# A change to a kernel

A Trainium2 kernel in Tile. Each change is traced through the code before it is run; then its result is given, and at the end why.

## The inputs

From the reference program:

~~~python
D_MODEL = 1024
BATCH = 1
SEQ = 1024
DEPTH = 1
DEC_BATCH = 8
DEC_SEQ = 1
PAST_LEN = 8192
PAGE_SIZE = 128
GLA_HEADS = 4
GLA_DK = D_MODEL // 2 // GLA_HEADS
GLA_DV = D_MODEL // GLA_HEADS
GLA_KEY_WIDTH = GLA_HEADS * GLA_DK
GLA_VAL_WIDTH = GLA_HEADS * GLA_DV
GATE_RANK = 16
GATE_TAU = 16.0
CHUNK = 64
POOL_WINDOWS = (2, 4, 8, 16)
POOL_GROUPS = 4
POOL_WIDTH = D_MODEL
POOL_GROUP_DIM = POOL_WIDTH // POOL_GROUPS
POOL_HIST = max(POOL_WINDOWS) - 1
N_MEM = 256
XA_HEADS = 4
XA_HEAD_DIM = D_MODEL // XA_HEADS
XA_WIDTH = XA_HEADS * XA_HEAD_DIM
N_BRANCH = 3
BRANCH_WIDTH = D_MODEL
EPS = 1e-6
SPLITS = (GLA_KEY_WIDTH, GLA_KEY_WIDTH, GLA_VAL_WIDTH, GLA_VAL_WIDTH, GATE_RANK,
          POOL_WIDTH, POOL_WIDTH, XA_WIDTH, XA_WIDTH, N_BRANCH * D_MODEL)
N_IN = sum(SPLITS)
kernel_name = 'gla_pool_xattn_hybrid_step'
_drawn_inputs = setup_inputs
def setup_inputs(seed: int = 0) -> dict:
    key = jax.random.key(seed)
    ks = jax.random.split(key, 24)
    f32 = jnp.float32
    nrm = lambda kk, shape, scale: jax.random.normal(kk, shape, f32) * scale
    return {
        'x_prompt': nrm(ks[0], (BATCH, SEQ, D_MODEL), 1.0),
        'x_sample': nrm(ks[1], (DEC_BATCH, DEC_SEQ, D_MODEL), 1.0),
        'mem_prompt': nrm(ks[2], (BATCH, N_MEM, D_MODEL), 1.0),
        'cache_mem_k': nrm(ks[3], (DEPTH, DEC_BATCH, N_MEM, XA_HEADS, XA_HEAD_DIM), 1.0),
        'cache_mem_v': nrm(ks[4], (DEPTH, DEC_BATCH, N_MEM, XA_HEADS, XA_HEAD_DIM), 1.0),
        'state_gla': nrm(ks[5], (DEPTH, DEC_BATCH, GLA_HEADS, GLA_DK, GLA_DV), 1.0),
        'state_pool': nrm(ks[6], (DEPTH, DEC_BATCH, POOL_HIST, POOL_WIDTH), 1.0),
        'w_in': nrm(ks[7], (DEPTH, D_MODEL, N_IN), D_MODEL ** -0.5),
        'w_a2': nrm(ks[8], (DEPTH, GATE_RANK, GLA_KEY_WIDTH), GATE_RANK ** -0.5),
        'b_a': nrm(ks[9], (DEPTH, GLA_KEY_WIDTH), 0.1),
        'gla_gain': 1.0 + nrm(ks[10], (DEPTH, GLA_VAL_WIDTH), 0.1),
        'pool_w': nrm(ks[11], (DEPTH, POOL_GROUPS, POOL_GROUP_DIM, POOL_GROUP_DIM), POOL_GROUP_DIM ** -0.5),
        'pool_scale': 1.0 + nrm(ks[12], (DEPTH, POOL_WIDTH), 0.1),
        'w_mk': nrm(ks[13], (DEPTH, D_MODEL, XA_WIDTH), D_MODEL ** -0.5),
        'w_mv': nrm(ks[14], (DEPTH, D_MODEL, XA_WIDTH), D_MODEL ** -0.5),
        'w_branch': nrm(ks[15], (DEPTH, N_BRANCH, BRANCH_WIDTH, D_MODEL), BRANCH_WIDTH ** -0.5),
        'w_out': nrm(ks[16], (DEPTH, D_MODEL, D_MODEL), D_MODEL ** -0.5),
        'norm_gain': 1.0 + nrm(ks[17], (DEPTH, D_MODEL), 0.1),
        'final_gain': 1.0 + nrm(ks[18], (D_MODEL,), 0.1),
    }
def setup_inputs(seed=0):
    import zlib
    import numpy as np
    out = dict(_drawn_inputs(seed))
    spreads = {}
    factors = {}
    for name, (base, spread) in spreads.items():
        noise = np.random.default_rng([zlib.crc32(name.encode()), seed]).standard_normal(out[name].shape)
        drawn = base * np.exp(spread * noise) if base else spread * noise
        out[name] = __import__('jax').numpy.asarray(drawn.astype(out[name].dtype))
    for name, factor in factors.items():
        out[name] = (out[name] * factor).astype(out[name].dtype)
    return out
~~~

## The kernel

This version passes the check below. Parts that the changes do not touch are left out, as marked.

~~~python
import math
from contextlib import ExitStack
import concourse.bass as bass
import concourse.tile as tile
from concourse import mybir
from concourse.masks import make_identity
from concourse._compat import with_exitstack
F32 = mybir.dt.float32
F32R = mybir.dt.float32r
I32 = mybir.dt.int32
U8 = mybir.dt.uint8
BF16 = mybir.dt.bfloat16
AF = mybir.ActivationFunctionType
ALU = mybir.AluOpType
AX = mybir.AxisListType
P = 128
D = 1024
T = 1024
NS = 8
TT = T + NS
NK = D // P
NH = 4
DK = 128
DV = 256
NM = 256
EPS = 1e-6
TAU = 16.0
CH = ((0, 384), (384, 384), (768, 264))
HT = TT // 2
QT = HT // 2
CT = 256
GATE = 16
NE = 30
NR = 14
WORK_A, WORK_B = 493.0, 108.0
WINDOWS = (2, 4, 8, 16)
HIST = 15
O_Q, O_K, O_V, O_G, O_A, O_U, O_PG, O_XQ, O_XG, O_M = (
    0, 512, 1024, 2048, 3072, 3088, 4112, 5136, 6160, 7184)
EW = 1032
EXP_LN_SET = 6
@with_exitstack
def trunk_kernel(ctx: ExitStack, tc: tile.TileContext,
                 x_p, x_s, mem, ck, cv, st_gla, st_pool, w_in, w_a2, b_a, gla_gain,
                 pool_w, pool_scale, w_mk, w_mv, w_branch, w_out, norm_gain, final_gain,
                 y_p, y_s, o_mk, o_mv, o_gla_p, o_pool_p, o_gla_s, o_pool_s):
    nc = tc.nc
    x_p, x_s, mem = x_p[0], x_s[:, 0, :], mem[0]
    ck, cv, st_gla, st_pool = ck[0], cv[0], st_gla[0], st_pool[0]
    w_in, w_a2, b_a, gla_gain = w_in[0], w_a2[0], b_a[0], gla_gain[0]
    pool_w, pool_scale, w_mk, w_mv = pool_w[0], pool_scale[0], w_mk[0], w_mv[0]
    w_branch, w_out, norm_gain = w_branch[0], w_out[0], norm_gain[0]
    y_p, y_s = y_p[0], y_s[:, 0, :]
    o_mk, o_mv = (o[0, 0].rearrange("m h d -> m (h d)") for o in (o_mk, o_mv))
    o_gla_p, o_pool_p, o_gla_s, o_pool_s = o_gla_p[0, 0], o_pool_p[0, 0], o_gla_s[0], o_pool_s[0]
    nosync = mybir.DependencyInfo(mybir.DependencyClass.NoSync, mybir.DependencyReason.DATA)
    table = {"load": None, "others": [], "exps": [], "new": []}
    def exp_ln_table():
        load = nc.scalar.add_instruction(mybir.InstLoadActFuncSet(
            act_func_set_id=EXP_LN_SET, name=nc.get_next_instruction_name(), engine=nc.scalar.engine,
            ins=[], outs=[]))
        for i in table["others"]:
            tc.add_manual_dep(load.ins, i.ins.name, nosync, reason="table set")
        table["load"], table["others"] = load, []
    def act(out, x, func, **kw):
        i = nc.scalar.activation(out, x, func, **kw)
        if func in (AF.Sigmoid, AF.Silu):
            table["others"].append(i)
            for e in table["exps"]:
                tc.add_manual_dep(i.ins, e.ins.name, nosync, reason="table set")
        else:
            tc.add_manual_dep(i.ins, table["load"].ins.name, nosync, reason="table set")
            table["new"].append(i)
        return i
    def other_table():
        table["exps"], table["new"] = table["new"], []
    exp_ln_table()
    cp = ctx.enter_context(tc.tile_pool(name="cp", bufs=1))
    dr = ctx.enter_context(tc.tile_pool(name="dr", bufs=1, space=bass.MemoryType.DRAM))
    ep = ctx.enter_context(tc.tile_pool(name="ep", bufs=NE))
    wk = ctx.enter_context(tc.tile_pool(name="wk", bufs=1))
    ps = ctx.enter_context(tc.tile_pool(name="ps", bufs=1, space=bass.MemoryType.PSUM))
    ctx.enter_context(tc.manual_schedule(engines={nc.tensor.engine, nc.sync.engine}))
    def PX():
        return ps.tile([P, 512], F32, tag="px", name="px", bufs=6)
    def PZ():
        return ps.tile([P, 512], F32, tag="pz", name="pz", bufs=2)
    def shaped(t, shape):
        n = math.prod(shape)
        t = t[:, :n]
        if len(shape) == 2:
            t = t.rearrange("p (a b) -> p a b", a=shape[0])
        elif len(shape) == 3:
            t = t.rearrange("p (a b c) -> p a b c", a=shape[0], b=shape[1])
        return t
    def E(shape, dt=F32, name="e"):
        return shaped(ep.tile([P, EW], dt, tag="e", name=name), shape)
    def R(shape, dt=F32, name="r"):
        return shaped(wk.tile([P, 512], dt, tag="ring", name=name, bufs=NR), shape)
    def V(shape, dt=F32, name="v"):
        return shaped(wk.tile([P, 512], dt, tag="own", name=name, bufs=4), shape)
    def RAW(name):
        return wk.tile([P, 4, CT], F32, tag="raw", name=name, bufs=3)
    def W2(name, dt=F32R):
        return wk.tile([P, 4, P], dt, tag="w2", name=name, bufs=8)
    def Q(name):
        return wk.tile([P, QT], F32, tag="q", name=name, bufs=5)
    def tiny(w, name="t", bufs=8):
        return wk.tile([P, 16], F32, tag="t", name=name, bufs=bufs)[:, :w]
    ident = cp.tile([P, P], F32, name="ident")
    make_identity(nc, ident)
    nmask = cp.tile([P, P], U8, name="nmask")
    mkf = R([P], name="mkf")
    nc.gpsimd.memset(mkf, 1.0)
    nc.gpsimd.affine_select(out=mkf, in_=mkf, compare_op=ALU.is_ge, fill=0.0,
                            base=-1, pattern=[[-1, P]], channel_multiplier=1)
    nc.vector.tensor_copy(nmask, mkf)
    zeros = cp.tile([P, P], F32, name="zeros")
    nc.gpsimd.memset(zeros, 0.0)
    smask = cp.tile([P, CT], BF16, name="smask")
    nc.gpsimd.memset(smask, 1.0)
    nc.gpsimd.memset(smask.rearrange("p (c t) -> p c t", t=64)[:, :, 0:1], 0.0)
    epst = cp.tile([P, 4], F32, name="epst")
    nc.gpsimd.memset(epst[:, 1:2], 1.0)
    nc.gpsimd.memset(epst[:, 2:3], -0.5 * math.log(DK))
    one_c, lnq_c = epst[:, 1:2], epst[:, 2:3]
    vec = cp.tile([P, 32], F32, name="vec")
    rows = R([P], name="rows")
    nc.vector.memset(rows, 0.0)
    for n, src in ((0, norm_gain), (8, gla_gain), (16, pool_scale), (24, b_a)):
        nc.scalar.dma_start(out=rows[n:n + src.shape[0] // P], in_=src.rearrange("(k p) -> k p", p=P))
    def vectors():
        t = PZ()
        nc.tensor.transpose(t[:, :32], rows[:32], ident[:32, :32])
        nc.vector.tensor_copy(vec, t[:, :32])
    ngain, ggain, pscale, bav = vec[:, 0:8], vec[:, 8:16], vec[:, 16:24], vec[:, 24:28]
    rc = cp.tile([P, 4, 16], F32, name="rc")
    rci = tiny(16, "rci").bitcast(I32)
    nc.gpsimd.iota(rci, pattern=[[1, 16]], base=1, channel_multiplier=0)
    rcf = tiny(16, "rcf")
    nc.vector.tensor_copy(rcf, rci)
    for g, w in enumerate(WINDOWS):
        nc.vector.tensor_scalar(rc[:, g, :], rcf, float(w), None, op0=ALU.min)
    nc.vector.reciprocal(rc, rc)
    sel = cp.tile([P, 4, NS], F32, name="sel")
    nc.gpsimd.memset(sel, 1.0)
    for g, w in enumerate(WINDOWS):
        nc.gpsimd.affine_select(out=sel[:120, g, :], in_=sel[:120, g, :], compare_op=ALU.is_ge, fill=0.0,
                                base=-(HIST + 1 - w), pattern=[[-HIST, NS]], channel_multiplier=1)
        nc.gpsimd.affine_select(out=sel[:120, g, :], in_=sel[:120, g, :], compare_op=ALU.is_ge, fill=0.0,
                                base=HIST - 1, pattern=[[HIST, NS]], channel_multiplier=-1)
    pm = cp.tile([P, 2, NS, 32], F32, name="pm")
    nc.vector.memset(pm, 0.0)
    qm = pm[:, 0]
    w2 = cp.tile([P, 512], F32, name="w2")
    nc.vector.memset(w2, 0.0)
    ssq = cp.tile([P, 16], F32, name="ssq")
    nc.vector.memset(ssq, 1.0)
    smp = cp.tile([P, 33 * NS], F32, name="smp")
    brs = [cp.tile([P, NK, NS], F32, name=f"brs{n}") for n in range(3)]
    als = cp.tile([P, NS], F32, name="als")
    S_XQ, S_Q, S_K, S_V, S_U = 0, 8, 12, 16, 24
    def smp_of(j, n=1):
        return smp[:, NS * j:NS * (j + n)].rearrange("p (a b) -> p a b", a=n)
    def scratch(n, name, shape):
        return [dr.tile(list(shape), F32, name=f"{name}{i}") for i in range(n)]
    PAIR = (P, 4, HT)
    xq_scr, v_scr = scratch(NH, "xqs", (NS, 256)), scratch(NH, "vs", (NS, 256))
    acc_scr = [scratch(NK, f"acc{n}_", (P, TT)) for n in range(2)]
    mkv_scr = [scratch(NH, f"mkvs{o}", (P, 2, DV)) for o in range(2)]
    al_scr = scratch(2, "als", (P, HT))
    q_scr, k_scr, v_scr4 = (scratch(n, s, PAIR) for n, s in ((2, "qsc"), (2, "ksc"), (4, "vsc")))
    u_scr, xq_raw = (scratch(4, s, PAIR) for s in ("usc", "xqsc"))
# ... lines 174 to 176 left out
    last = {}
    def split(dst_hi, dst_lo, src, scale=None):
        if scale is None:
            last["hi"] = nc.scalar.activation(dst_hi, src, AF.Copy)
            last["lo"] = nc.vector.tensor_tensor(dst_lo, src, dst_hi.bitcast(F32), op=ALU.subtract)
        else:
            nc.scalar.activation(dst_hi, src, AF.Copy, scale=scale)
            nc.vector.scalar_tensor_tensor(dst_lo, src, scale, dst_hi.bitcast(F32), op0=ALU.mult, op1=ALU.subtract)
    def split_r(src, shape, name, scale=None):
        hi, lo = R(shape, F32R, name + "h"), R(shape, F32R, name + "l")
        split(hi, lo, src, scale)
        return hi, lo
    def split_in(x, shape, name, scale=None):
        hi, lo = R(shape, F32R, name + "h"), x.bitcast(F32R)
        split(hi, lo, x, scale)
        return hi, lo
    def mm3(out, lh, ll, rh, rl, start, stop, more=False):
        nc.tensor.matmul(out, lhsT=lh, rhs=rh, start=start, stop=False, skip_group_check=more)
        nc.tensor.matmul(out, lhsT=lh, rhs=rl, start=False, stop=False, skip_group_check=more)
        nc.tensor.matmul(out, lhsT=ll, rhs=rh, start=False, stop=stop, skip_group_check=more)
    def rstd_of(ssq, inv_n, parts=P):
        n = ssq.shape[-1]
        v = tiny(n, "rv")[:parts]
        r = tiny(n, "rr")[:parts]
        q = tiny(n, "rq")[:parts]
        nc.vector.tensor_scalar(v, ssq, inv_n, EPS, op0=ALU.mult, op1=ALU.add)
        act(r, v, AF.Ln)
        act(r, r, AF.Exp, scale=-0.5)
        nc.vector.tensor_tensor(q, r, r, op=ALU.mult)
        nc.vector.tensor_tensor(q, q, v, op=ALU.mult)
        nc.vector.tensor_scalar(q, q, -0.5, 1.5, op0=ALU.mult, op1=ALU.add)
        nc.vector.tensor_tensor(r, r, q, op=ALU.mult)
        return r
    xs_t = E([D], name="xs")[:NS]
    nc.sync.dma_start(out=xs_t, in_=x_s)
    x_t, memx = [], []
    def load_x(tb):
        x_t.append(E([D], name=f"x{tb}"))
        nc.sync.dma_start(out=x_t[tb], in_=x_p[tb * P:(tb + 1) * P, :])
    for tb in range(4):
        load_x(tb)
    wa = R([NK, 32], name="wa")
    nc.vector.memset(wa, 0.0)
    def small_loads():
        nc.sync.dma_start(out=wa[:, :, :GATE], in_=w_in[:, O_A:O_A + GATE].rearrange("(k p) n -> p k n", p=P))
        for j in range(4):
            nc.sync.dma_start(out=w2[32 * j:32 * j + GATE], in_=w_a2)
    ORDER = (2, 0, 1)
    class Pair:
        def __init__(self, src, dst, s0=None, gated=None):
            self.src, self.dst, self.s0, self.gated, self.raw = src, dst, s0, gated, [None, None]
        def load(self, i):
            raw = RAW("raw")
            nc.sync.dma_start(out=raw, in_=self.src.rearrange("(k p) n -> p k n", p=P)[:, 4 * i:4 * i + 4])
            self.raw[i] = raw
        def operands(self):
            lo, hi = self.raw
            a11, a12, a21, a22 = lo[:, :, :P], hi[:, :, :P], lo[:, :, P:], hi[:, :, P:]
            def of(x, y, op, s=None):
                s = wk.tile([P, 4, P], F32, tag="ws", name="ws", bufs=2) if s is None else s
                nc.vector.tensor_tensor(s, x, y, op=op)
                return s
            def parts(src, name):
                h, l = W2(name + "h"), W2(name + "l")
                split(h, l, src)
                return h, l
            yield parts(a11, "a11")
            yield parts(a12, "a12")
            s1 = of(a21, a22, ALU.add)
            s2 = of(s1, a11, ALU.subtract)
            yield parts(s2, "s2")
            yield parts(s1, "s1")
            yield parts(of(a11, a21, ALU.subtract), "s3")
            yield parts(of(a12, s2, ALU.subtract, s2), "s4")
            yield parts(a22, "a22")
    def cols_of(off):
        return w_in[:, off:off + 2 * P]
    pairs = []
    for off, dst, s0, n in ((O_XQ, xq_raw, S_XQ, 4), (O_Q, q_scr, S_Q, 2), (O_K, k_scr, S_K, 2),
                            (O_V, v_scr4, S_V, 4), (O_U, u_scr, S_U, 4)):
        pairs += [Pair(cols_of(off + 2 * P * j), dst[j], s0=s0 + 2 * j) for j in range(n)]
    for n in ORDER:
        pairs += [Pair(cols_of(O_M + n * D + 2 * P * j), m_scr[n][j]) for j in range(4)]
    for n, off in ((2, O_XG), (0, O_G), (1, O_PG)):
        pairs += [Pair(cols_of(off + 2 * P * j), br_scr[n][j], gated=(n, j)) for j in range(4)]
    NPAIR = len(pairs)
    seq = [(0, 0)]
    for i in range(NPAIR):
        seq += [(i, j) for j in range(1, 5)]
        if i + 1 < NPAIR:
            seq.append((i + 1, 0))
        seq += [(i, 5), (i, 6)]
    RIGHT = ("11", "21", "t2", "t1", "t3", "22", "t4")
    AHEAD = 3
    left, prep = {}, {"n": 0}
    def prepare(n):
        while prep["n"] < min(n + 1, len(seq)):
            i, j = seq[prep["n"]]
            p = pairs[i]
            if j == 0:
                p.gen = p.operands()
            left[i, j] = next(p.gen)
            if (i, j) == (0, 1):
                pairs[1].load(0)
            if j == 4 and i + 1 < NPAIR:
                pairs[i + 1].load(1)
            elif j == 6 and i + 2 < NPAIR:
                pairs[i + 2].load(0)
            prep["n"] += 1
    for i in range(2):
        pairs[0].load(i)
    for tb in range(4, 8):
        load_x(tb)
    small_loads()
    for a in range(2):
        memx.append(E([D], name=f"memx{a}"))
        nc.sync.dma_start(out=memx[a], in_=mem[a * P:(a + 1) * P, :])
    memT = []
    def mem_transposed():
        for k2 in range(NK // 2):
            t = PZ()
            for j in range(2):
                for a in range(2):
                    k = 2 * k2 + j
                    nc.tensor.transpose(t[:, j * NM + a * P: j * NM + (a + 1) * P], memx[a][:, k * P:(k + 1) * P], ident)
            memT.append(R([2, NM], name="memT"))
            nc.vector.tensor_copy(memT[k2].rearrange("p j m -> p (j m)"), t)
    def mem_weights(n):
        h, o = divmod(n, 2)
        raw = [R([2, DV], name="wm") for _ in range(4)]
        for i in range(4):
            nc.sync.dma_start(out=raw[i], in_=(w_mk, w_mv)[o][i * 256:(i + 1) * 256, h * DV:(h + 1) * DV]
                              .rearrange("(k p) n -> p k n", p=P))
        return raw
# ... lines 311 to 327 left out
    def norm_rows(ts, cols):
        for j, x in enumerate(ts):
            m = x.shape[0]
            jk = E([D], name="junk")
            nc.scalar.activation(jk[:m], x, AF.Square, accum_out=ssq[:m, cols + j:cols + j + 1])
        r = rstd_of(ssq[:, cols:cols + len(ts)], 1.0 / D)
        for j, x in enumerate(ts):
            m = x.shape[0]
            if j % 2:
                nc.scalar.activation(x, x, AF.Copy, scale=r[:m, j:j + 1])
            else:
                nc.vector.tensor_scalar(x, x, r[:m, j:j + 1], None, op0=ALU.mult)
# ... lines 340 to 352 left out
    def sample_columns(ts, i, h):
        tv = ts.rearrange("p (k b) -> p k b", b=NS)
        for k2 in range(4):
            nc.vector.tensor_tensor(h[k2][:, :, 512:HT], tv[:, 2 * k2:2 * k2 + 2, 4 * i:4 * i + 4],
                                    ngain[:, 2 * k2:2 * k2 + 2, None].to_broadcast([P, 2, 4]), op=ALU.mult)
# ... lines 358 to 371 left out
    def operand(name, k, src):
        hi, lo = (E([2, HT], F32R, name=f"o{name}{k}{j}") for j in range(2))
        split(hi, lo, src)
        ops.setdefault(name, []).append((hi, lo))
    def product(acc, n, start):
        i, j = seq[n]
        lh, ll = left[i, j]
        for c in range(2):
            for k in range(4):
                hi, lo = ops[RIGHT[j]][k // 2]
                rh, rl = (x[:, k % 2, c * QT:(c + 1) * QT] for x in (hi, lo))
                mm3(acc[c][:, :QT], lh[:, k, :], ll[:, k, :], rh, rl, start and k == 0, k == 3, not start)
            yield c
# ... lines 385 to 387 left out
        def saved(acc, c, name):
            r = Q(name)
            nc.scalar.activation(r, acc[c][:, :QT], AF.Copy)
            return r
        def piece(t, h, c):
            return t[:, h, c * QT:(c + 1) * QT]
        def diagonal(x, e):
            if e == 0:
                return x[:, 0:16].rearrange("p (a b) -> p a b", b=4)[:, 0:4:3]
            return x[:, 4:12].rearrange("p (a b) -> p a b", b=4)
# ... lines 398 to 410 left out
        def gate(t, h):
            if p.gated:
                act(t[:, h], t[:, h], AF.Silu)
        def mixed(e):
            if p.gated:
                n, g = p.gated
                for i in range(2):
                    ch, hf = divmod((0, 3, 1, 2)[2 * e + i], 2)
                    p.mix[e].append(loaded(mix_scr[n][g][:, ch, 512 * hf:512 * hf + 512], [512], "mix"))
# ... lines 420 to 469 left out
    def chunk_of(scr, c):
        return scr[:, c // 2:4:2, (c % 2) * CT:(c % 2 + 1) * CT]
    def mix_chunk(n, h, c):
        return mix_scr[n][h][:, :, c * CT:(c + 1) * CT]
    def loaded(src, shape, name, alloc=None):
        t = (alloc or R)(shape, name=name)
        nc.sync.dma_start(out=t, in_=src)
        return t
    def column0(t, d):
        return t.rearrange("p (i d j r) -> p i d j r", i=2, d=2, j=4)[:, :, d, :, 0]
    def perm8(ap):
        return ap.rearrange("p (i j) -> p i j", i=2)
    cross = {}
    def cross_load(h):
        cross["raw", h] = [loaded(mkv_scr[o][h], [2, DV], "mkv") for o in range(2)]
    def cross_memory(h):
        mk, mv = cross["raw", h]
        t = PZ()
        for i in range(2):
            for a in range(2):
                nc.tensor.transpose(t[:, i * NM + a * P:i * NM + (a + 1) * P], mk[:, a, i * P:(i + 1) * P], ident)
        cross["mk", h] = split_r(t.rearrange("p (i m) -> p i m", i=2), [2, NM], "mkT")
        cross["mv", h] = split_in(mv, [2, DV], "mvs")
    def cross_fetch(h, c):
        cross["xq", h, c] = loaded(chunk_of(xq_raw[h], c), [2, CT], "xq")
    def cross_queries(h, c):
        cross["q", h, c] = split_in(cross["xq", h, c], [2, CT], "xqs", 1.0 / 16.0)
# ... lines 497 to 514 left out
    def cross_weights(h, c):
        p = cross["p", h, c]
        t = PZ()
        for a in range(2):
            for j in range(2):
                nc.tensor.transpose(t[:, (2 * a + j) * P:(2 * a + j + 1) * P], p[:, j, a * P:(a + 1) * P], ident)
        cross["pT", h, c] = split_r(t.rearrange("p (a t) -> p a t", a=2), [2, CT], "pT")
    def cross_values(h, c):
        ph, pl_ = cross["pT", h, c]
        vh, vl = cross["mv", h]
        g = R([2, CT], name="xo")
        t = PZ()
        for i in range(2):
            cs = slice(i * P, (i + 1) * P)
            for a in range(2):
                mm3(t[:, i * CT:(i + 1) * CT], vh[:, a, cs], vl[:, a, cs], ph[:, a], pl_[:, a], a == 0, a == 1)
        nc.scalar.activation(g, t.rearrange("p (i t) -> p i t", i=2), AF.Copy)
        nc.gpsimd.dma_start(out=mix_chunk(2, h, c), in_=g)
    def cross_rows(h):
        xs = tiny(16, "xs").rearrange("p (i b) -> p i b", i=2)
        nc.vector.tensor_scalar(xs, smp_of(S_XQ + 2 * h, 2), 1.0 / 16.0, None, op0=ALU.mult)
        t = PZ()
        for i in range(2):
            nc.tensor.transpose(t[:NS, i * P:(i + 1) * P], xs[:, i], ident)
        qn = R([DV], name="qn")
        nc.scalar.activation(qn[:NS], t[:NS, :DV], AF.Copy)
        nc.gpsimd.dma_start(out=xq_scr[h], in_=qn[:NS])
    def cross_sample(h):
# ... lines 543 to 547 left out
        sc = wk.tile([P, 16], F32, tag="sc", name="sc", bufs=2)
        def fetch(b2):
            kc = [loaded(ck[2 * b2 + bb, :, h, :].rearrange("(a p) d -> p a d", p=P), [2, DV], "kc", V) for bb in range(2)]
            qb = V([2, DV], name="qb")
            nc.sync.dma_start(out=qb, in_=xq_scr[h][2 * b2:2 * b2 + 2].partition_broadcast(P))
            return kc, qb
# ... lines 554 to 586 left out
        def own_values(i):
            return [loaded(cv[4 * i + j, :, h, :].rearrange("(a p) d -> p a d", p=P), [2, DV], "vc", V) for j in range(4)]
# ... lines 589 to 591 left out
        cs = R([2, DV], name="cs")
# ... lines 593 to 611 left out
        def scores(n):
            cross_scores(n // 4, n % 4)
        def memory(n):
            if n % 4 == 0:
                cross_memory(n // 4)
        def weights(n):
            cross_weights(n // 4, n % 4)
        def values(n):
            cross_values(n // 4, n % 4)
# ... lines 621 to 654 left out
    def chain_of(gens):
        for g in gens:
            yield from g
    gla = {}
    def gate_exps(t, w, h, z, m):
        nc.scalar.activation(z, t, AF.Abs, bias=bav[:, h:h + 1])
        nc.vector.tensor_scalar(m, t, bav[:, h:h + 1], 0.0, op0=ALU.add, op1=ALU.min)
        act(z, z, AF.Exp, scale=-1.0)
        act(z, z, AF.Ln, bias=one_c)
        nc.vector.tensor_tensor(m, m, z, op=ALU.subtract)
    def gla_load(h, c):
        alc = wk.tile([P, CT], F32, tag="alc", name="alc", bufs=2)
        nc.sync.dma_start(out=alc, in_=al_scr[c // 2][:, (c % 2) * CT:(c % 2 + 1) * CT])
        kq = R([2, CT], name="kq")
        for j, scr in enumerate((k_scr, q_scr)):
            nc.sync.dma_start(out=kq[:, j], in_=scr[h // 2][:, 2 * (h % 2) + c // 2, (c % 2) * CT:(c % 2 + 1) * CT])
        gla["in", h, c] = alc, kq
    def gla_gates(h, c):
# ... lines 673 to 680 left out
        dec = wk.tile([P, 4], F32, tag="dec", name="dec", bufs=3)
        d2 = dec.rearrange("p (c e) -> p c e", e=2)
        act(d2, bl, AF.Exp, scale=1.0 / TAU)
        decp = wk.tile([P, 2], F32, tag="decp", name="decp", bufs=3)
        nc.vector.tensor_tensor(decp, d2[:, :, 0], d2[:, :, 1], op=ALU.mult)
        blp = wk.tile([P, 4], F32, tag="blp", name="blp", bufs=2)
# ... lines 687 to 692 left out
        act(z, b, AF.Exp, scale=1.0 / TAU, bias=lnq_c)
# ... lines 694 to 697 left out
        act(z, b, AF.Exp, scale=-1.0 / TAU)
# ... lines 699 to 701 left out
        act(z, z, AF.Exp, scale=1.0 / TAU)
# ... lines 703 to 705 left out
        c, cs = pr // 2, slice((pr % 2) * P, (pr % 2 + 1) * P)
        v = gla["v", h, c]
        kq, kiqi, _ = gla["g", h, c]
# ... lines 709 to 717 left out
    def gla_recur(h, pr):
        c, cs = pr // 2, slice((pr % 2) * P, (pr % 2 + 1) * P)
        hi, lo = gla["w", h, pr]
        _, kiqi, decp = gla["g", h, c]
# ... lines 722 to 728 left out
        s2 = wk.tile([P, DV], F32, tag="st", name="st", bufs=2)
# ... lines 730 to 736 left out
        if pr % 2 == 0:
            sq = wk.tile([P, 2], F32, tag="sq", name="sq", bufs=3)
            gla["o", h, c] = R([2, DV], name="on"), sq
        on, sq = gla["o", h, c]
        nc.scalar.activation(on[:, pr % 2], to, AF.Copy)
        nc.scalar.activation(to, to, AF.Square, accum_out=sq[:, pr % 2:pr % 2 + 1])
# ... lines 743 to 746 left out
    def gla_values(h, c):
        gla["v", h, c] = loaded(chunk_of(v_scr4[h], c), [2, CT], "v")
    def gla_out(h, c):
        on, _ = gla["o", h, c]
        g = R([2, CT], name="go")
        t = PZ()
        for i in range(2):
            for j in range(2):
                nc.tensor.transpose(t[:, i * CT + j * P:i * CT + (j + 1) * P], on[:, j, i * P:(i + 1) * P], ident)
        for i in range(2):
            nc.scalar.activation(g[:, i], t[:, i * CT:(i + 1) * CT], AF.Copy, scale=ggain[:, 2 * h + i:2 * h + i + 1])
        nc.gpsimd.dma_start(out=mix_chunk(0, h, c), in_=g)
    def gla_rows(h):
        t = PZ()
        for i in range(2):
            nc.tensor.transpose(t[:NS, i * P:(i + 1) * P], smp_of(S_V + 2 * h + i)[:, 0], ident)
        vs = R([DV], name="vs")
        nc.scalar.activation(vs[:NS], t[:NS, :DV], AF.Copy)
        nc.gpsimd.dma_start(out=v_scr[h], in_=vs[:NS])
    def gla_sample(h):
# ... lines 767 to 773 left out
        dec = wk.tile([P, NS], F32, tag="as", name="as", bufs=2)
        act(dec, m, AF.Exp, scale=1.0 / TAU)
        nc.vector.tensor_scalar(qm[:, :, 0], smp_of(S_Q + h)[:, 0], DK ** -0.5, None, op0=ALU.mult)
        yield 2
        ks = smp_of(S_K + h)[:, 0]
        def fetch(b0):
            s0 = loaded(st_gla[b0:b0 + 2, h].rearrange("b k v -> k b v"), [2, DV], "s0", V)
            vb = V([2, DV], name="vb")
            nc.sync.dma_start(out=vb, in_=v_scr[h][b0:b0 + 2].partition_broadcast(P))
            return s0, vb
        def states(b0, s0, vb):
            for i in range(2):
                b = b0 + i
                nc.scalar.activation(s0[:, i], s0[:, i], AF.Copy, scale=dec[:, b:b + 1])
                nc.vector.scalar_tensor_tensor(s0[:, i], vb[:, i], ks[:, b:b + 1], s0[:, i], op0=ALU.mult, op1=ALU.add)
            nc.gpsimd.dma_start(out=o_gla_s[b0:b0 + 2, h].rearrange("b k v -> k b v"), in_=s0)
            return s0
        os_ = R([2, DV], name="os")
        sq = wk.tile([P, 2], F32, tag="sqs", name="sqs", bufs=2)
# ... lines 793 to 823 left out
    def gla_steps():
        samples = chain_of(gla_sample(h) for h in range(NH))
        N = 16
# ... lines 827 to 861 left out
    HALO = 16
    def pool_steps():
        def group_fetch(g):
            raw = loaded(pool_w[g].rearrange("(k p) n -> p k n", p=P), [2, DV], "pwr", V)
            hist = V([DV], name="hist")
            nc.sync.dma_start(out=hist[:NS * HIST], in_=st_pool.rearrange("b j c -> (b j) c")[:, g * DV:(g + 1) * DV])
            return raw, hist
        fetched = group_fetch(0)
        for g, w in enumerate(WINDOWS):
# ... lines 871 to 881 left out
            ds = wk.tile([P, 2, NS], F32, tag="ds", name="ds", bufs=2)
# ... lines 883 to 923 left out
            def mixed(c):
                dh, dl = diffs[c]
                gt = R([2, CT], name="po")
                t = PZ()
                for i in range(2):
                    cs = slice(i * P, (i + 1) * P)
                    for k in range(2):
                        mm3(t[:, i * CT:(i + 1) * CT], pw[0][:, k, cs], pw[1][:, k, cs], dh[:, k], dl[:, k], k == 0, k == 1)
                for i in range(2):
                    nc.scalar.activation(gt[:, i], t[:, i * CT:(i + 1) * CT], AF.Copy, scale=pscale[:, 2 * g + i:2 * g + i + 1])
                nc.gpsimd.dma_start(out=mix_chunk(1, g, c), in_=gt)
# ... lines 935 to 946 left out
            for c in range(4):
# ... lines 948 to 951 left out
                mixed(c)
                yield 4 + g if c < 3 else 2
            t = PZ()
            for i in range(2):
                nc.tensor.transpose(t[:HIST, i * P:(i + 1) * P], us_[3, i][:, HALO + CT - HIST:HALO + CT], ident)
            hr = R([DV], name="hp")
            nc.scalar.activation(hr[:HIST], t[:HIST, :DV], AF.Copy)
            nc.gpsimd.dma_start(out=o_pool_p[:, g * DV:(g + 1) * DV], in_=hr[:HIST])
            yield 1
    mem = mem_units()
    def mix():
        yield from cross_steps()
        yield from gla_steps()
    class Stream:
        def __init__(self, steps, work, first, last):
            self.steps, self.work, self.first, self.last, self.done, self.over = steps, work, first, last, 0, False
        def run(self, slot):
            while self.done < self.work * (slot - self.first) / (self.last - self.first):
                cost = next(self.steps, None)
                if cost is None:
                    self.over = True
                    break
                self.done += cost
        def rest(self):
            self.done += sum(self.steps)
            assert abs(self.done - self.work) < 9, self.done
    streams = [Stream(mix(), WORK_A, 14 * 2, int(14 * 25.5)), Stream(pool_steps(), WORK_B, int(14 * 25.5), 14 * 36 - 6)]
    state = {"slot": 0}
    def fill():
        s = state["slot"] = state["slot"] + 2
        next(mem, None)
        streams[0].run(s)
        if streams[0].over:
            streams[1].run(s)
    def emit(n, ahead=AHEAD):
        prepare(n + ahead)
        if seq[n] == (28, 0):
            streams[0].rest()
            other_table()
        elif seq[n] == (36, 0):
            streams[1].rest()
        for _ in run_product(n):
            pass
        fill()
# ... lines 996 to 998 left out
    ts = PZ()
    for k in range(NK):
        nc.tensor.transpose(ts[:, k * NS:(k + 1) * NS], xs_t[:, k * P:(k + 1) * P], ident[:NS, :NS])
    tss = brs[0].rearrange("p k b -> p (k b)")
# ... lines 1003 to 1007 left out
    with tc.issue_after(last["hi"].ins), tc.issue_after(last["lo"].ins):
        prepare(0)
        norm_rows(x_t[4:], 8)
    emit(0, 0)
    mem_transposed()
    nc.gpsimd.dma_start(out=o_pool_s[:, 0:HIST - 1, :], in_=st_pool[:, 1:HIST, :])
    prepare(1)
    half_transposed(1, hB)
# ... lines 1016 to 1022 left out
    for k in range(2):
        nc.vector.tensor_tensor(hA[k], hB[k], hA[k], op=ALU.subtract)
        t2.append(E([2, HT], name="t2"))
        nc.vector.tensor_tensor(t2[k], hB[k + 2], hA[k], op=ALU.subtract)
        operand("t2", k, t2[k])
    emit(1)
    next(mem)
    for k in range(2):
        operand("t1", k, hA[k])
    emit(2)
    next(mem)
    for k in range(2):
        nc.vector.tensor_tensor(hB[k], hB[k + 2], hB[k], op=ALU.subtract)
        operand("t3", k, hB[k])
    emit(3)
    next(mem)
    for k in range(2):
        operand("22", k, hB[k + 2])
    emit(4)
    for k in range(2):
        nc.vector.tensor_tensor(hA[k + 2], hA[k + 2], t2[k], op=ALU.subtract)
        operand("t4", k, hA[k + 2])
    for n in range(5, len(seq)):
        emit(n)
    def branch_k(n, k):
        hi, lo = E([2, HT], F32R, name=f"bh{n}"), E([2, HT], F32R, name=f"bl{n}")
        for hf in range(2):
            row = br_scr[n][k // 2][:, 2 * (k % 2) + hf]
            raw = loaded(row[:, :512], [512], "brr")
            split(hi[:, hf, :512], lo[:, hf, :512], raw)
        nc.sync.dma_start(out=brs[n][:, k].rearrange("p (h b) -> p h b", h=2),
                          in_=br_scr[n][k // 2][:, 2 * (k % 2):2 * (k % 2) + 2, 512:HT])
        split(hi[:, :, 512:HT], lo[:, :, 512:HT], brs[n][:, k].rearrange("p (h b) -> p h b", h=2))
        return hi.rearrange("p h t -> p (h t)"), lo.rearrange("p h t -> p (h t)")
    units = [(o, n, d) for o, n in enumerate(ORDER) for d in range(NK)]
    inputs = {}
    def fetch(u):
        o, n, d = units[u]
        raw = RAW("wbr").rearrange("p a b -> p (a b)").rearrange("p (k n) -> p k n", k=NK)
        nc.sync.dma_start(out=raw, in_=w_branch[n][:, d * P:(d + 1) * P].rearrange("(k p) n -> p k n", p=P))
        w = []
        for i in range(2):
            h, l = W2("wbh"), W2("wbl")
            split(h, l, raw[:, 4 * i:4 * i + 4])
            w.append((h, l))
        sig = E([TT], name="sig")
        nc.sync.dma_start(out=sig.rearrange("p (h t) -> p h t", h=2), in_=m_scr[n][d // 2][:, 2 * (d % 2):2 * (d % 2) + 2])
        act(sig, sig, AF.Sigmoid)
        acc = None
        if o > 0:
            acc = E([TT], name="acc")
            nc.sync.dma_start(out=acc, in_=acc_scr[o - 1][d])
        inputs[u] = w, sig, acc
    mg, late = [None] * NK, []
    mgs = [cp.tile([P, NK, NS], F32R, name=f"mgs{i}") for i in range(2)]
    def mg_split(d, s):
        hi, lo = E([TT], F32R, name=f"mg{d}h"), E([TT], F32R, name=f"mg{d}l")
        split(hi, lo, s)
        mg[d] = hi, lo
        for x, y in zip((hi, lo), mgs):
            nc.gpsimd.tensor_copy(y[:, d].rearrange("p (h b) -> p h b", h=2),
                                  x.bitcast(F32).rearrange("p (h t) -> p h t", h=2)[:, :, 512:HT])
    wo = {}
    def w_out_unit(k, hf):
        raw = loaded(w_out[k * P:(k + 1) * P, 512 * hf:512 * hf + 512], [512], "wor", V)
        if hf and k < 2:
            hi, lo = (W2("wo").rearrange("p a b -> p (a b)") for _ in range(2))
        elif hf:
            e = E([2, 512], F32R, name="woe")
            hi, lo = e[:, 0], e[:, 1]
        elif k < 1:
            hi, lo = V([512], F32R, "woh"), V([512], F32R, "wol")
        else:
            hi, lo = R([512], F32R, "woh"), R([512], F32R, "wol")
        split(hi, lo, raw)
        wo[k, hf] = hi, lo
    br = {}
    fetch(0)
    for u, (o, n, d) in enumerate(units):
        if d == 0:
            br = [branch_k(n, k) for k in range(NK)]
        if u + 1 < len(units):
            fetch(u + 1)
        w, sig, acc = inputs.pop(u)
        ts = [PX() for _ in CH]
        for k in range(NK):
            lh, ll = (x[:, k % 4, :] for x in w[k // 4])
            for t, (c0, cw) in zip(ts, CH):
                mm3(t[:, :cw], lh, ll, br[k][0][:, c0:c0 + cw], br[k][1][:, c0:c0 + cw], k == 0, k == NK - 1)
        for t, (c0, cw) in zip(ts, CH):
            cs = slice(c0, c0 + cw)
            nc.vector.tensor_tensor(sig[:, cs], t[:, :cw], sig[:, cs], op=ALU.mult)
            if o > 0:
                nc.vector.tensor_tensor(sig[:, cs], acc[:, cs], sig[:, cs], op=ALU.add)
        if o < 2:
            nc.gpsimd.dma_start(out=acc_scr[o][d], in_=sig)
        else:
            if d < 5:
                mg_split(d, sig)
            else:
                late.append((d, sig))
            if d >= 2:
                w_out_unit(d - 2, 0)
    w_out_unit(6, 0)
    w_out_unit(7, 0)
    for d, s in late:
        mg_split(d, s)
    for k in range(NK):
        w_out_unit(k, 1)
    exp_ln_table()
    fg = E([D], name="fg")
    nc.sync.dma_start(out=fg, in_=final_gain.partition_broadcast(P))
    order = (0, 1, 2, 3, 4, 5, 6, 8, 7)
    for tb in order:
        m = P if tb < 8 else NS
        def tokens(k, i):
            c0 = (tb // 4) * HT + (tb % 4) * P
            return mg[k][i][:, c0:c0 + P] if tb < 8 else mgs[i][:, k]
        x = RAW("xr").rearrange("p a b -> p (a b)")[:m]
        nc.sync.dma_start(out=x, in_=x_p[tb * P:(tb + 1) * P] if tb < 8 else x_s)
        sq = tiny(4, "sq")[:m]
        parts = [(0, 512, 512), (512, 1024, 256 if tb == order[-1] else 512)]
        n = 0
        for a, b, step in parts:
            t = PX()
            for k in range(NK):
                wh, wl = wo[k, a // 512]
                mm3(t[:m], tokens(k, 0), tokens(k, 1), wh, wl, k == 0, k == NK - 1)
            for c in range(a, b, step):
                hs, ts_ = slice(c, c + step), slice(c - a, c - a + step)
                nc.vector.tensor_tensor(x[:, hs], t[:m, ts_], x[:, hs], op=ALU.add)
                nc.scalar.activation(t[:m, ts_], x[:, hs], AF.Square, accum_out=sq[:, n:n + 1])
                n += 1
        for i in range(1, n):
            nc.vector.tensor_tensor(sq[:, 0:1], sq[:, 0:1], sq[:, i:i + 1], op=ALU.add)
        r = rstd_of(sq[:, 0:1], 1.0 / D, m)
        dst = y_p[tb * P:(tb + 1) * P] if tb < 8 else y_s
        for hf in range(2):
            hs = slice(hf * 512, (hf + 1) * 512)
            nc.vector.scalar_tensor_tensor(x[:, hs], x[:, hs], r, fg[:m, hs], op0=ALU.mult, op1=ALU.mult)
            (nc.scalar if hf else nc.sync).dma_start(out=dst[:, hs], in_=x[:, hs])
_INS = ['x_prompt', 'x_sample', 'mem_prompt', 'cache_mem_k', 'cache_mem_v', 'state_gla', 'state_pool',
        'w_in', 'w_a2', 'b_a', 'gla_gain', 'pool_w', 'pool_scale', 'w_mk', 'w_mv', 'w_branch', 'w_out',
        'norm_gain', 'final_gain']
_OUTS = [((1, 1024, 1024), 'float32'), ((8, 1, 1024), 'float32'),
         ((1, 1, 256, 4, 256), 'float32'), ((1, 1, 256, 4, 256), 'float32'),
         ((1, 1, 4, 128, 256), 'float32'), ((1, 1, 15, 1024), 'float32'),
         ((1, 8, 4, 128, 256), 'float32'), ((1, 8, 15, 1024), 'float32')]
def kernel(**inputs):
    import numpy as _np
    import concourse.bacc as _bacc
    import concourse.tile as _tile
    from concourse import mybir as _mybir
# ... lines 1176 to 1178 left out
    for name in _INS:
        a = _np.ascontiguousarray(inputs[name])
        arrays[f"in_{name}_dram"] = a
        args.append(nc.dram_tensor(f"in_{name}_dram", a.shape, _mybir.dt.from_np(a.dtype), kind="ExternalInput").ap())
    for i, (shape, dtype) in enumerate(_OUTS):
        dt = _mybir.dt.from_np(_np.dtype(dtype))
        args.append(nc.dram_tensor(f"out_{i}_dram", shape, dt, kind="ExternalOutput").ap())
    with _tile.TileContext(nc) as tc:
        trunk_kernel(tc, *args)
    r = _run(nc, [arrays], core_ids=[0])
    return tuple(r.results[0][f"out_{i}_dram"] for i in range(len(_OUTS)))
~~~

## The check

Each version is built for the chip and then run in the instruction-level simulator with its race detector on. The run must end, and the outputs must be finite and agree with the reference within bounds. A version can fail by a data race, a semaphore race, a deadlock, NaN or inf, wrong values, a read of memory that it has not written, or a refusal by the build. The simulator fills memory that was never written with NaN and refuses most reads of bytes that still belong to an earlier tile. Tile gives a tile its slot at its first write; tiles of one tag take their slots in the order in which the code first writes them, while other ready work may be reordered; a deadlock over slots is found when the kernel is built.

## Change 1, to the kernel above

~~~diff
--- before.py
+++ after.py
@@ -202,10 +202,9 @@
         nc.vector.tensor_scalar(v, ssq, inv_n, EPS, op0=ALU.mult, op1=ALU.add)
         act(r, v, AF.Ln)
         act(r, r, AF.Exp, scale=-0.5)
-        nc.vector.tensor_tensor(q, r, r, op=ALU.mult)
+        nc.vector.scalar_tensor_tensor(q, r, -0.5, r, op0=ALU.mult, op1=ALU.mult)
         nc.vector.tensor_tensor(q, q, v, op=ALU.mult)
-        nc.vector.tensor_scalar(q, q, -0.5, 1.5, op0=ALU.mult, op1=ALU.add)
-        nc.vector.tensor_tensor(r, r, q, op=ALU.mult)
+        nc.vector.scalar_tensor_tensor(r, q, 1.5, r, op0=ALU.add, op1=ALU.mult)
         return r
     xs_t = E([D], name="xs")[:NS]
     nc.sync.dma_start(out=xs_t, in_=x_s)
@@ -1042,8 +1041,6 @@
     for k in range(2):
         nc.vector.tensor_tensor(hA[k + 2], hA[k + 2], t2[k], op=ALU.subtract)
         operand("t4", k, hA[k + 2])
-    for n in range(5, len(seq)):
-        emit(n)
     def branch_k(n, k):
         hi, lo = E([2, HT], F32R, name=f"bh{n}"), E([2, HT], F32R, name=f"bl{n}")
         for hf in range(2):
@@ -1067,25 +1064,35 @@
             w.append((h, l))
         sig = E([TT], name="sig")
         nc.sync.dma_start(out=sig.rearrange("p (h t) -> p h t", h=2), in_=m_scr[n][d // 2][:, 2 * (d % 2):2 * (d % 2) + 2])
-        act(sig, sig, AF.Sigmoid)
         acc = None
         if o > 0:
             acc = E([TT], name="acc")
             nc.sync.dma_start(out=acc, in_=acc_scr[o - 1][d])
         inputs[u] = w, sig, acc
+    br = []
+    for n in range(5, len(seq)):
+        for _ in range({7: 2, 5: 1, 4: 1, 3: 1, 2: 1, 1: 1}.get(len(seq) - n, 0)):
+            br.append(branch_k(ORDER[0], len(br)))
+        if n == len(seq) - 2:
+            fetch(0)
+        emit(n)
+    br.append(branch_k(ORDER[0], 7))
     mg, late = [None] * NK, []
-    mgs = [cp.tile([P, NK, NS], F32R, name=f"mgs{i}") for i in range(2)]
+    mgs = [R([NK, 32], F32R, name=f"mgs{i}") for i in range(2)]
+    for y in mgs:
+        for k in range(0, NK, 4):
+            nc.gpsimd.tensor_copy(y[:, k:k + 4], zeros.rearrange("p (k b) -> p k b", k=4))
     def mg_split(d, s):
         hi, lo = E([TT], F32R, name=f"mg{d}h"), E([TT], F32R, name=f"mg{d}l")
         split(hi, lo, s)
         mg[d] = hi, lo
         for x, y in zip((hi, lo), mgs):
-            nc.gpsimd.tensor_copy(y[:, d].rearrange("p (h b) -> p h b", h=2),
+            nc.gpsimd.tensor_copy(y[:, d, :NS].rearrange("p (h b) -> p h b", h=2),
                                   x.bitcast(F32).rearrange("p (h t) -> p h t", h=2)[:, :, 512:HT])
     wo = {}
     def w_out_unit(k, hf):
         raw = loaded(w_out[k * P:(k + 1) * P, 512 * hf:512 * hf + 512], [512], "wor", V)
-        if hf and k < 2:
+        if hf and k < 4:
             hi, lo = (W2("wo").rearrange("p a b -> p (a b)") for _ in range(2))
         elif hf:
             e = E([2, 512], F32R, name="woe")
@@ -1096,14 +1103,13 @@
             hi, lo = R([512], F32R, "woh"), R([512], F32R, "wol")
         split(hi, lo, raw)
         wo[k, hf] = hi, lo
-    br = {}
-    fetch(0)
     for u, (o, n, d) in enumerate(units):
-        if d == 0:
+        if d == 0 and o:
             br = [branch_k(n, k) for k in range(NK)]
         if u + 1 < len(units):
             fetch(u + 1)
         w, sig, acc = inputs.pop(u)
+        act(sig, sig, AF.Sigmoid)
         ts = [PX() for _ in CH]
         for k in range(NK):
             lh, ll = (x[:, k % 4, :] for x in w[k // 4])
@@ -1130,37 +1136,54 @@
     for k in range(NK):
         w_out_unit(k, 1)
     exp_ln_table()
-    fg = E([D], name="fg")
+    fg = RAW("fg").rearrange("p a b -> p (a b)")
     nc.sync.dma_start(out=fg, in_=final_gain.partition_broadcast(P))
-    order = (0, 1, 2, 3, 4, 5, 6, 8, 7)
-    for tb in order:
-        m = P if tb < 8 else NS
-        def tokens(k, i):
-            c0 = (tb // 4) * HT + (tb % 4) * P
-            return mg[k][i][:, c0:c0 + P] if tb < 8 else mgs[i][:, k]
-        x = RAW("xr").rearrange("p a b -> p (a b)")[:m]
-        nc.sync.dma_start(out=x, in_=x_p[tb * P:(tb + 1) * P] if tb < 8 else x_s)
-        sq = tiny(4, "sq")[:m]
-        parts = [(0, 512, 512), (512, 1024, 256 if tb == order[-1] else 512)]
-        n = 0
-        for a, b, step in parts:
-            t = PX()
-            for k in range(NK):
-                wh, wl = wo[k, a // 512]
-                mm3(t[:m], tokens(k, 0), tokens(k, 1), wh, wl, k == 0, k == NK - 1)
-            for c in range(a, b, step):
-                hs, ts_ = slice(c, c + step), slice(c - a, c - a + step)
-                nc.vector.tensor_tensor(x[:, hs], t[:m, ts_], x[:, hs], op=ALU.add)
-                nc.scalar.activation(t[:m, ts_], x[:, hs], AF.Square, accum_out=sq[:, n:n + 1])
-                n += 1
-        for i in range(1, n):
-            nc.vector.tensor_tensor(sq[:, 0:1], sq[:, 0:1], sq[:, i:i + 1], op=ALU.add)
-        r = rstd_of(sq[:, 0:1], 1.0 / D, m)
-        dst = y_p[tb * P:(tb + 1) * P] if tb < 8 else y_s
-        for hf in range(2):
-            hs = slice(hf * 512, (hf + 1) * 512)
-            nc.vector.scalar_tensor_tensor(x[:, hs], x[:, hs], r, fg[:m, hs], op0=ALU.mult, op1=ALU.mult)
-            (nc.scalar if hf else nc.sync).dma_start(out=dst[:, hs], in_=x[:, hs])
+    ORDERS = ((8, 0, 1, 2, 3, 4, 5, 6, 7), (0, 1, 2, 3, 4, 5, 6, 8, 7))
+    rows_, sums = {}, {}
+    for hf, order in enumerate(ORDERS):
+        for tb in order:
+            m = P if tb < 8 else NS
+            if hf == 0:
+                x = (E([D], name="y") if tb < 8 else RAW("ys").rearrange("p a b -> p (a b)"))[:m]
+                nc.sync.dma_start(out=x, in_=x_p[tb * P:(tb + 1) * P] if tb < 8 else x_s)
+                rows_[tb], sums[tb] = x, wk.tile([P, 4], F32, tag="yq", name="yq", bufs=9)[:m]
+            x, sq = rows_[tb], sums[tb]
+            ends = [512] if hf == 0 or tb != 7 else [384, 512]
+            n, a = hf, 0
+            for b in ends:
+                t = PX()
+                cs = slice(512 * hf + a, 512 * hf + b)
+                for k in range(NK):
+                    wh, wl = (w[:, a:b] for w in wo[k, hf])
+                    if tb == 8:
+                        j = k % 4
+                        mm3(t[32 * j:32 * j + 32], mgs[0][:, k], mgs[1][:, k], wh, wl, k < 4, k >= 4)
+                    else:
+                        c0 = (tb // 4) * HT + (tb % 4) * P
+                        th, tl = (y[:, c0:c0 + P] for y in mg[k])
+                        mm3(t[:, :b - a], th, tl, wh, wl, k == 0, k == NK - 1)
+                for j in range(4 if tb == 8 else 1):
+                    nc.vector.tensor_tensor(x[:, cs], t[32 * j:32 * j + m, :b - a], x[:, cs], op=ALU.add)
+                jk = R([512], name="junk")
+                nc.scalar.activation(jk[:m, :b - a], x[:, cs], AF.Square, accum_out=sq[:, n:n + 1])
+                n, a = n + 1, b
+            if hf == 0:
+                continue
+            for i in range(1, n):
+                nc.vector.tensor_tensor(sq[:, 0:1], sq[:, 0:1], sq[:, i:i + 1], op=ALU.add)
+            r = rstd_of(sq[:, 0:1], 1.0 / D, m)
+            dst = y_p[tb * P:(tb + 1) * P] if tb < 8 else y_s
+            for h2 in range(2):
+                hs = slice(h2 * 512, (h2 + 1) * 512)
+                if tb == 7:
+                    nc.vector.tensor_tensor(x[:, hs], x[:, hs], fg[:m, hs], op=ALU.mult)
+                    if h2:
+                        nc.scalar.activation(x[:, hs], x[:, hs], AF.Copy, scale=r)
+                    else:
+                        nc.vector.tensor_scalar(x[:, hs], x[:, hs], r, None, op0=ALU.mult)
+                else:
+                    nc.vector.scalar_tensor_tensor(x[:, hs], x[:, hs], r, fg[:m, hs], op0=ALU.mult, op1=ALU.mult)
+                (nc.scalar if h2 and tb == 7 else nc.sync).dma_start(out=dst[:, hs], in_=x[:, hs])
 _INS = ['x_prompt', 'x_sample', 'mem_prompt', 'cache_mem_k', 'cache_mem_v', 'state_gla', 'state_pool',
         'w_in', 'w_a2', 'b_a', 'gla_gain', 'pool_w', 'pool_scale', 'w_mk', 'w_mv', 'w_branch', 'w_out',
         'norm_gain', 'final_gain']
~~~

### Trace

1. The hunks, in order.
 - `rstd_of`: three vector ops become two `scalar_tensor_tensor` ops; the tiles are tag `t`.
 - The main `emit` loop moves below `fetch`. It now calls `branch_k(ORDER[0], ...)` and `fetch(0)` inside it (tags `e`, `ring`, `w2`, `raw`).
 - `act(sig, sig, AF.Sigmoid)` moves from `fetch` into the unit loop.
 - `mgs` leaves pool `cp` and becomes two `R([NK, 32], F32R)` tiles of tag `ring`, zeroed by GpSimd copies. `mg_split` writes columns `:NS` of each block.
 - `w_out_unit`: with `hf` set, `k < 4` uses `w2`, formerly `k < 2`.
 - `br = {}` and `fetch(0)` before the unit loop go; `if d == 0 and o`.
 - `fg` moves from `e` to `raw`.
 - The output phase runs `hf` outermost. It gets `y` tiles (tag `e`), `ys` (tag `raw`), `yq` (9 bufs), `junk` (tag `ring`), and four column groups in one bank for tb 8.

2. `rstd_of`. Is it the same Newton step? q = (r * -0.5) * r, then q *= v, giving -0.5·r²·v. Then r = (q + 1.5) * r, which is r(1.5 - 0.5·r²·v). The old lines gave the same. All operands are SBUF tiles starting at partition 0, so the last line's two SBUF inputs share a quadrant.

3. Early `branch_k`. `pairs` holds 4+2+2+4+4 = 16, then 12, then 12, so NPAIR = 40 and `seq` has 280 entries. The last nine are (39,0), (38,5), (38,6), (39,1), ..., (39,6). `len(seq) - n` = 7 is (38,6), 5 is (39,2), and 1 is (39,6).
 Is there room in tag `e`? `ops` holds 7 names * 2 * 2 = 28 of NE = 30. By distance 7, operand "11" has had its last use at (39,0), which frees 4; two `branch_k` calls take 4. At distance 5, "21" is done after (39,1): 4 more freed, 2 taken. Distances 4, 3, 2 and 1 each take 2 against 4 freed, and `sig` takes one. The count fits.
 Is the source written? Branch 2 belongs to pairs 28 to 31, which are emitted before the final pair. Tile tracks those DRAM tiles, although the lines of `finish` are left out.

4. `fetch(0)` at n = 278, which is (39,5). It needs 4 `w2` tiles of 8. `left` for (39,5) and (39,6) holds 4, while those of (39,4) and earlier are consumed by products already emitted. It needs one `raw` of 3, with two held by pair 39. Both fit. `br` then has 2+1+1+1+1+1 = 7 entries, and `br.append(branch_k(ORDER[0], 7))` makes 8, so `br[k]` is good for k = 0..7 in o = 0. For o = 1 and 2 the list is rebuilt.

5. The Sigmoid move. `sig` is loaded in `fetch(u)` and activated in iteration u, before `t * sig`. `act` ties each Sigmoid behind `table["exps"]` and collects it in `others`, and `exp_ln_table()` ties its load behind all of them afterwards. For u = 0 the call comes after every emit, so `other_table()` has already run at (28,0). That closes it.

6. `mgs` bytes. Tile [P, 512] is shaped to 8 * 32 = 256 columns. The zero fill covers k = 0..3 and 4..7 with `zeros` viewed as (4, 32) = 128 columns. Each `mg_split(d)` fills 8 of the 32 columns, and the other 24 are zero. So every byte of `mgs[i][:, k]` is written before the matmul; GpSimd touches only SBUF.

7. Lifetime of `mgs` in the ring. Its first write is before the unit loop, and its last read is tb 8 with hf = 1, the eighth entry of `ORDERS[1]`. It therefore occupies two of the NR = 14 `ring` slots throughout. Who else holds `ring` slots in that span? In `w_out_unit` with hf = 0, k = 0 goes to `V`, and the unchanged `else` branch, `hi, lo = R([512], F32R, "woh"), R([512], F32R, "wol")`, serves k = 1..7: 14 tiles. The old version had `mgs` in `cp`, so 14 tiles met exactly 14 slots; the `brr` tiles were dead by then. Now 14 + 2 = 16 are live.

8. Can any of them be released in time? Calls run `w_out_unit(d - 2, 0)` for d = 2..7 (k = 0..5), then 6 and 7. With 12 slots beside `mgs`, k = 1..6 takes all 12. `w_out_unit(7, 0)` then needs two more for `woh` and `wol`, whose first writer is `split`.
 A slot frees when some `wo[k, 0]` or an `mgs` tile has seen its last reader. `wo[1, 0]` is last read at hf = 0, tb = 7, the ninth entry of `ORDERS[0]`. `mgs` is read still later.
 The first group of that phase, tb = 8 at hf = 0, loops k over all eight and reads `wo[7, 0]` at k = 7. The tensor engine is in `manual_schedule`, so its matmuls keep the code's order: tb 7 at hf = 0 comes after tb 8's k = 7. Hence `split` into `wo[7, 0]` waits for a slot, the slot waits for tb 7's matmuls, and these wait behind a matmul that reads `wo[7, 0]`. This is a cycle.

9. Does reordering help? Tiles of one tag are first written in code order, so `mgs` precedes the `wo` tiles and cannot be postponed past them. The hunk for hf = 1 moves k = 2, 3 to `w2` and gives nothing back to the ring, because hf = 1 formerly used `e` there. `junk` adds more ring tiles, after the block. No constant changes, so NR stays 14.

10. The remaining tags. `w2` with hf = 1: k = 0..3 takes 8 of 8, after the last weights are consumed. `e`: 16 `mg` tiles, 4 `woe` and 8 `y` make 28 of 30. `raw`: `fg` and `ys` take two of 3. `yq` is 9 small tiles against the 512 bytes `mgs` frees from `cp`. None of these blocks.

11. tb 8 in PSUM. Group j = k % 4 writes partitions 32j..32j+31 of one bank, starting at k < 4 and stopping at k >= 4. The Trainium skill's PSUM page says a first matmul clears bits over the bank times the quadrants it writes, so the four open groups stay separate. The sums read `t[32*j:32*j+8]` from PSUM with `x` from SBUF, so only one tensor input lies in PSUM, and there are never two SBUF inputs in different quadrants. Output starts of 0, 32, 64 and 96 are the allowed column positions.

12. Output order. `x[:, cs]` at hf = 1 covers columns 512..1023, split 384/128 for tb 7 through `ends`. `sq` columns written are 0 at hf = 0, then 1 (and 2 for tb 7), and the sum runs over 1..n-1. All are written before being read, so the values would be right if the code ran.

13. Weighing. One fault is certain on every schedule: 16 simultaneously live tiles in a 14-slot tag, with the reader order fixed on the tensor engine. The other places closed on their own lines. A slot deadlock is expected when the kernel is built, over `wo[7, 0]`.

Verdict before the run: it deadlocks (chance of passing: 4 in 100).

### Result

The version deadlocked.

~~~text
DeadlockException: Deadlock detected!
Tile woh_17286 (needed by I-17288, InstActivation from kernel.py::180) is waiting for a slot of tag 'ring' of pool 'wk' (bufs=14); all of that tag's slots are held by mgs0_14730, mgs1_14731, woh_16874, woh_16982, woh_17084, woh_17186, woh_17274, woh_17280, wol_16875, wol_16983, wol_17085, wol_17187, wol_17275, wol_17281.
If the tiles on a line above must be live at the same time, raise bufs= for their tag or give some of them another tag.
  line 1209, in kernel: with _tile.TileContext(nc) as tc:
~~~

## Trying a fix

Steps 7 and 8 found this fault: `woh_17286` is the high half of `wo[7, 0]`, and the 14 holders are `mgs0_14730`, `mgs1_14731` and six `woh`/`wol` pairs. The repair must take tiles out of `ring` without enlarging SBUF and leave slots for `junk`.

~~~diff
--- before.py
+++ after.py
@@ -1093,5 +1093,5 @@
     def w_out_unit(k, hf):
         raw = loaded(w_out[k * P:(k + 1) * P, 512 * hf:512 * hf + 512], [512], "wor", V)
-        if hf and k < 4:
+        if (k < 2 if hf else k >= 6):
             hi, lo = (W2("wo").rearrange("p a b -> p (a b)") for _ in range(2))
         elif hf:
~~~

`ring` then holds two `mgs` tiles and ten for k = 1 to 5, leaving two for `junk`. `w2` holds 4 + 4 of 8, first written after the unit loop's weights. The new risk is `e`: 16 `mg`, 6 `woe` and 8 `y` tiles make exactly 30 of 30. No byte is added. The four column groups in one bank for tb 8 have not been exercised yet and remain the main doubt. Chance of passing: 85 in 100.

The patched version was refused by the build.

~~~text
DOES NOT COMPILE: (Matmult: I-17360)Source Kernel "kernel:"File "kernel.py",line 194 [INTERNAL_ERROR] [NCC_IXCG864] ISA check failed
 6# 0x00005643D916659B in bin/walrus_driver
[cut]
~~~

### A second try, on top of the first

The first fault is gone: slots no longer deadlock, and code generation is reached, where a fault that it hid shows. The message, cut at its end, names Matmult `I-17360`, `kernel.py` line 194. Counting from `split` at line 180, line 194 is the first matmul of `mm3`. Number 17360 lies shortly after 17288, the `woh` split, so it likely belongs to tb 8, which opens `ORDERS[0]`. Its output `t[32 * j:32 * j + 32]` starts at partitions 32, 64 and 96 for k = 1, 2 and 3, with F32R operands. The Trainium skill's PSUM page says float32r matmuls force `col_grp=0xf`, all column groups, which leaves no narrower column tile. Step 11 weighed only the start partitions. The repair starts tb 8 at partition 0 in one group, with eight columns as before.

~~~diff
--- before.py
+++ after.py
@@ -1157,12 +1157,10 @@
                     wh, wl = (w[:, a:b] for w in wo[k, hf])
                     if tb == 8:
-                        j = k % 4
-                        mm3(t[32 * j:32 * j + 32], mgs[0][:, k], mgs[1][:, k], wh, wl, k < 4, k >= 4)
+                        mm3(t[:m], mgs[0][:, k, :NS], mgs[1][:, k, :NS], wh, wl, k == 0, k == NK - 1)
                     else:
                         c0 = (tb // 4) * HT + (tb % 4) * P
                         th, tl = (y[:, c0:c0 + P] for y in mg[k])
                         mm3(t[:, :b - a], th, tl, wh, wl, k == 0, k == NK - 1)
-                for j in range(4 if tb == 8 else 1):
-                    nc.vector.tensor_tensor(x[:, cs], t[32 * j:32 * j + m, :b - a], x[:, cs], op=ALU.add)
+                nc.vector.tensor_tensor(x[:, cs], t[:m, :b - a], x[:, cs], op=ALU.add)
                 jk = R([512], name="junk")
                 nc.scalar.activation(jk[:m, :b - a], x[:, cs], AF.Square, accum_out=sq[:, n:n + 1])
~~~

All eight k now accumulate into `t[:8]`, opened at k = 0 and closed at k = 7, the form that the passing kernel used. One add takes the sum into `x`. `mgs` columns 0 to 7 are written by `mg_split`, and slots do not change. The residual doubt is the new split of tb 7 into 384 and 128 columns, and any race or value fault that the refusal kept from running. Chance of passing: 88 in 100.

The patched version passed the check.

The pass confirms the slot repair and, for tb 8, the return to partition 0. Which column position drew the refusal is not shown, and nothing was run on a chip. Both faults are cured. Given up are the four column groups; columns 8 to 31 of each block of `mgs` are now zeroed but not read, so by the code those copies could go, though no patched version without them was run. "Step 11 weighed only the start partitions" is false: it also weighed `has_written` bits and the vector operands.

## Why change 1 failed

The rule that decides the first fault is a count taken from the code: where the order of the readers is fixed, as `manual_schedule` fixes it here on the tensor engine, the tiles of a tag that live until the first reader able to free one may not outnumber its `bufs`, unless that reader comes before the one that needs the next slot. Before the change `mgs` lay in `cp`, so `ring` met its 14 `wo` tiles with 14 slots.

The second fault was hidden by the first, because code generation comes after the slots are settled. Its likely rule is that a float32r matmul takes all column groups, as the Trainium skill's PSUM page states, so its output cannot sit in a column tile at partition 32, 64 or 96. The message names a matmul and its line, but gives no reason beyond a failed ISA check; that reading rests on the page and on the patched version's pass. The last patch also narrows the output from 32 partitions to 8 and merges the four groups, so its pass does not single out the start partition. Before the change tb 8 wrote `t[:m]` from partition 0.

On a chip. The build stops while the instructions are being ordered, so no program exists and nothing reaches a chip.

The trace in hindsight. Step 8 decided the deadlock and holds. Step 11 does not stand as a whole: it accepted start partitions 0, 32, 64 and 96 without weighing the F32R operands, and the build refused a first matmul of `mm3`, likely one of these. Step 13's sentence that the other places closed on their own lines is therefore false too. Step 12's claim about the values was never tested for the four groups with F32R operands, because neither printed version with them got past the build.

Step 3 rested partly on the left-out `finish` for the branch data. The patched version keeps the early `branch_k` calls, `fetch(0)`, the moved Sigmoid, the `rstd_of` form and the 384/128 split of tb 7, and its pass settles these together for the simulator.

To carry over. When a change moves a long-lived tile from its own pool into a shared rotating tag, count the tiles of that tag alive up to the first reader that could free one, and compare with `bufs`. Follow the fixed matmul order to see whether that reader stands behind one needing the next slot. When a matmul's output moves to another column position, weigh the operand dtype as well as the start partition.
